# A change to a kernel

A Trainium2 kernel in raw Bass. Each change is traced through the code before it is run; then its result is given, and at the end why.

## The inputs

From the reference program:

~~~python
D_MODEL = 1024
BATCH = 1
SEQ = 256
DEPTH = 2
CHUNK = 64
Q_BLOCK = 128
A_HEADS = 8
A_HEAD_DIM = 64
A_WIDTH = A_HEADS * A_HEAD_DIM
IDX_HEADS = 8
IDX_DIM = 64
TOPK_MAX = 256
B_WIDTH = 512
B_GROUPS = 8
SHORT_CONV = 3
C_WIDTH = 512
POOL_WINDOWS = (2, 4, 8, 16)
C_GROUPS = len(POOL_WINDOWS)
C_GROUP_DIM = C_WIDTH // C_GROUPS
D_HEADS = 8
D_NOPE = 64
D_ROPE = 32
D_V = 64
Q_LORA = 384
KV_LORA = 256
ROPE_BASE = 10000.0
D_FF = 2816
FFN_CONV = 3
LN_EPS = 1e-5
RMS_EPS = 1e-6
DN_ALPHA = (2 * DEPTH) ** 0.25
DN_BETA = (8 * DEPTH) ** -0.25
NEG = -1e30
EVEN_SIZES = (A_WIDTH, A_WIDTH, A_WIDTH, IDX_HEADS * IDX_DIM, IDX_DIM, IDX_HEADS,
              B_WIDTH, B_WIDTH, B_WIDTH)
EVEN_IN = sum(EVEN_SIZES)
EVEN_OUT = A_WIDTH + B_WIDTH
ODD_SIZES = (C_WIDTH, Q_LORA, KV_LORA, D_ROPE)
ODD_IN = sum(ODD_SIZES)
ODD_OUT = C_WIDTH + D_HEADS * D_V
N_EVEN = (DEPTH + 1) // 2
N_ODD = DEPTH // 2
DEPTH_2 = 1
HEAD_DIM = 64
N_HEADS_SB = 8
N_HEADS_FOX = 8
N_HEADS_MOBA = 8
def setup_inputs(seed=0):
    out = dict(first_inputs(seed))
    for name, value in second_inputs(seed + 1).items():
        if name != "x":
            out[name + "_2"] = value
    return out
def setup_inputs(seed=0):
    import zlib
    import numpy as np
    out = dict(_drawn_inputs(seed))
    spreads = {}
    factors = {'ada_b': 3.943,
     'ln_mix_g': 3.239,
     'ln_mix_b': 2.726,
     'ln_ffn_g': 3.396,
     'ln_ffn_b': 3.044,
     'q_norm_g': 8.0,
     'w_uq': 3.067,
     'kv_norm_g': 8.0,
     'norm_mix_2': 4.403,
     'norm_mlp_2': 9.459,
     'norm_final_2': 7.376}
    for name, (base, spread) in spreads.items():
        noise = np.random.default_rng([zlib.crc32(name.encode()), seed]).standard_normal(out[name].shape)
        drawn = base * np.exp(spread * noise) if base else spread * noise
        out[name] = __import__('jax').numpy.asarray(drawn.astype(out[name].dtype))
    for name, factor in factors.items():
        out[name] = (out[name] * factor).astype(out[name].dtype)
    return out
~~~

## The kernel

This version passes the check below. Parts that the changes do not touch are left out, as marked.

~~~python
from contextlib import ExitStack
import numpy as np
import concourse.bass as bass
from concourse import mybir
ALU = mybir.AluOpType
ACT = mybir.ActivationFunctionType
AX = mybir.AxisListType
F32 = mybir.dt.float32
F32R = mybir.dt.float32r
P = 128
S = 256
TT = S // P
D = 1024
KD = D // P
# ... lines 15 to 18 left out
D_FF = 2816
NB_FF = D_FF // P
# ... lines 21 to 40 left out
AC = 512
# ... lines 42 to 83 left out
def build(nc, W, consts, out):
# ... lines 85 to 108 left out
    def ffn_units(f, w_up, nb, half):
        g0 = len(units)
        for b in range(nb):
            if half:
                units.append(dict(name="ffn", width=CHUNKW, src=w_up, c0=(P * b, half + P * b), kind="pair"))
# ... lines 114 to 116 left out
    FFN_G0 = [ffn_units(0, W["ffn_w_up"][0], NB_FF, D_FF)]
# ... lines 118 to 132 left out
    FFN_G0.append(ffn_units(1, W["ffn_w_up"][1], NB_FF, D_FF))
# ... lines 134 to 146 left out
    FFN_NB = [NB_FF, NB_FF, NB_FF2]
    FFN_D0 = [0, NB_FF, 2 * NB_FF]
# ... lines 149 to 175 left out
    for half in range(2):
        turn(("modr", 0, 0, half), half)
    turn(("modc", 0, 1), 2)
    turn(("last", 0), 3)
# ... lines 180 to 183 left out
    for half in range(2):
        turn(("modr", 1, 0, half), half)
# ... lines 186 to 196 left out
    turn(("last", 1), 3)
# ... lines 198 to 210 left out
    turn(("last", 2), 3)
# ... lines 212 to 214 left out
    with ctx:
# ... lines 216 to 222 left out
        rawd = [sb(f"raw_down{i}", [P, D]) for i in range(2)]
        down = sb("down", [P, 2, 2, D], F32R)
# ... lines 225 to 229 left out
        yh = sb("y_hi", [P, KD, S], F32R)
        yl = sb("y_lo", [P, KD, S], F32R)
# ... lines 232 to 280 left out
        acth = [yh[:, i, :] for i in range(2)]
        actl = [yl[:, i, :] for i in range(2)]
# ... lines 283 to 290 left out
        var = small[:, 116:120]
        rstd = small[:, 120:124]
        ssq = small[:, 124:126]
        half_neg = small[:, 216:220]
        ccol = small[:, 128:144].rearrange("p (t h) -> p t h", t=2)
        bfor = small[0:8, 144:145]
        table_scratch = small[:, 152:153]
        fold = small[:, 220:228]
        sqs = small[:, 164:168]
        zrow = accg[:, 0:1344].rearrange("p (t n) -> p t n", t=TT)
        urow = accg[:, 1344:2368].rearrange("p (t n) -> p t n", t=TT)
        bandm = accg[:, 2368:2368 + 4 * N_BAND].rearrange("p (g n) -> p g n", g=4)
        pooled = accg[:, 3008:4032].rearrange("p (g n) -> p g n", g=4)
        qrow = work[:, 1536:2048].rearrange("p (t n) -> p t n", t=TT)
        rt = [work[:, 2048:2176], work[:, 2176:2304]]
        qrot = work[:, 2304:2816].rearrange("p (t n) -> p t n", t=TT)
        krot = work[:, 2816:3072].rearrange("p (t n) -> p t n", t=TT)
        pool_w = ada1[:, 0:512].rearrange("p (g n) -> p g n", g=4)
        qrT = att[:, 1, 0:512].rearrange("p (b t) -> p b t", b=2)
        krT = att[:, 1, 512:768]
        sq_scr = att[:, 1, 768:768 + Q_LORA]
        latn = att[:, 1, 1152:1152 + 1280].rearrange("p (t n) -> p t n", t=TT)
        downf = down[:, :, :, :].rearrange("p a b n -> p (a b n)")
        lat_h = downf[:, 0:1280].rearrange("p (k t) -> p k t", k=5)
        lat_l = downf[:, 1280:2560].rearrange("p (k t) -> p k t", k=5)
        gates = accg[:, :].rearrange("p (k t) -> p k t", k=24)
# ... lines 317 to 322 stand in the diff
        raw_in = [sem(f"raw_in{i}") for i in range(4)]
        rawd_in = [sem(f"rawd_in{i}") for i in range(2)]
        ada_in = [sem(f"ada_in{i}") for i in range(2)]
        mod_in = [sem(f"mod_in{i}") for i in range(2)]
        hi_up, lo_up, hi_dn, lo_dn = sem("hi_up"), sem("lo_up"), sem("hi_dn"), sem("lo_dn")
        down_done = sem("down_done")
        c_in, stage_in, const_in, x_in, ln_in, pw_in, out_done = (sem(n) for n in (
            "c_in", "stage_in", "const_in", "x_in", "ln_in", "pool_w_in", "out_done"))
        grow_in = [sem(f"gate_rows_in{i}") for i in range(2)]
        dve_chain, act_chain, pool_chain = sem("dve_chain"), sem("act_chain"), sem("pool_chain")
        cond_exp, ada_acc = sem("cond_exp"), sem("ada_acc")
        mod_done, mod_row, gate_rows = sem("mod_done"), sem("mod_row"), sem("gate_rows")
        gate_sum, gate_copied = sem("gate_sum"), sem("gate_copied")
        row_ready, h_hi, x_scaled, x_ready = (sem(n) for n in ("row_ready", "h_hi", "x_scaled", "x_ready"))
        h_lo_pool, h_lo_dve = sem("h_lo_pool"), sem("h_lo_dve")
        var_ready, rstd_ready = sem("var_ready"), sem("rstd_ready")
        idx_relu, wi_rows, bg_ready = sem("idx_relu"), sem("wi_rows"), sem("bg_ready")
        max_ready, exp_done, pv_done, o_hi = (sem(n) for n in ("max_ready", "exp_done", "pv_done", "o_hi"))
        cg_ready, yb_hi = sem("cg_ready"), sem("yb_hi")
        tap_done, gate_done, silu_done, prod_done, act_hi, act_lo = (sem(n) for n in (
            "tap_done", "gate_done", "silu_done", "prod_done", "act_hi", "act_lo"))
        lat_sq, lat_norm, lat_hi = sem("lat_sq"), sem("lat_norm"), sem("lat_hi")
        pool_hi, rot_ready, band_in = (sem(n) for n in ("pool_hi", "rot_ready", "band_in"))
        f_log, c_ready = sem("f_log"), sem("c_ready")
        z_ready, soft_log, w_ready = sem("z_ready"), sem("soft_log"), sem("w_ready")
        final_sq, final_gain, out_ready = sem("final_sq"), sem("final_gain"), sem("out_ready")
        gate_ready, mix_ready, mix_hi = sem("gate_ready"), sem("mix_ready"), sem("mix_hi")
        ATT_N = {DSA: 0, MLA: 1, FOX: 2, MOBA: 3, "stick": 4}
        ATT_OUT = {DSA: (yh[:, 0:4, :], yl[:, 0:4, :]), MLA: (yh[:, 4:8, :], yl[:, 4:8, :]),
# ... lines 352 to 370 left out
        class Chain:
# ... lines 372 to 381 left out
            def enter(self, i, first, per):
                self.start = self.base + self.k
                self.base, self.k = i * per + (self.start - first * per), 0
# ... lines 385 to 404 left out
        DONE = {a: [[g for g, part in fill if part == 1] for fill in f] for a, f in FILL.items()}
# ... lines 406 to 415 left out
        SUM_AFTER = [MOD_FFN + NB_FF - 1 + i for i in range(3)]
        MOD_FFN1 = MOD_FFN + NB_FF + 2
# ... lines 418 to 444 left out
        def half_of(layer, j, half):
            return W["ada_w"][layer][AC * half:AC * (half + 1), AC * j:AC * (j + 1)].rearrange("(t p) n -> p t n", p=P)
# ... lines 447 to 450 left out
        def _(sp_):
            def load_unit(g):
# ... lines 453 to 455 left out
                if u["kind"] == "pair":
                    dst = raw[s][:, :].rearrange("p (t a n) -> p t a n", t=KD, a=2)
                    for a in range(2):
                        src = u["src"][:, u["c0"][a]:u["c0"][a] + P].rearrange("(t p) n -> p t n", p=P)
                        sp_.dma_start(dst[:, :, a, :], src).then_inc(landed, 16)
                elif u["kind"] == "heads":
                    nkt, n = u["nkt"], u["n"]
                    for t in range(nkt):
                        dst = raw[s][:, at + t * n:at + (t + 1) * n].rearrange("p (h c) -> p h c", h=u["nh"])
                        src = u["src"][t * P:(t + 1) * P, u["h0"]:u["h0"] + u["nh"], u["c0"]:u["c0"] + u["hc"]]
                        sp_.dma_start(dst, src).then_inc(landed, 16)
                else:
                    nkt, n = u["nkt"], u["n"]
                    dst = raw[s][:, at:at + nkt * n].rearrange("p (t n) -> p t n", t=nkt)
                    src = u["src"][:, u["c0"]:u["c0"] + n].rearrange("(t p) n -> p t n", p=P)
                    m = nkt // 2
                    for a, b in ((0, m), (m, nkt)):
                        sp_.dma_start(dst[:, a:b, :], src[:, a:b, :]).then_inc(landed, 16)
# ... lines 474 to 507 left out
            def load_up(f, b, i, k):
# ... lines 509 to 511 left out
                if u["kind"] == "pair":
                    dst = raw[s][:, :].rearrange("p (t a n) -> p t a n", t=KD, a=2)
                    for a in range(2):
                        src = u["src"][:, bass.ds(b * P + a * D_FF, P)].rearrange("(t p) n -> p t n", p=P)
                        sp_.dma_start(dst[:, :, a, :], src).then_inc(raw_in[s], 16)
                else:
                    dst = raw[s][:, 0:KD * P].rearrange("p (t n) -> p t n", t=KD)
                    for a in range(2):
                        src = u["src"][a * 512:(a + 1) * 512, bass.ds(b * P, P)].rearrange("(t p) n -> p t n", p=P)
                        sp_.dma_start(dst[:, 4 * a:4 * a + 4, :], src).then_inc(raw_in[s], 16)
            def load_down(f, b, k):
                d0 = FFN_D0[f]
                if not (isinstance(b, int) and d0 + b < 2):
                    sp_.wait_ge(lo_dn, b + (d0 - 1))
                sp_.dma_start(rawd[k][:, :], FFN_DOWN[f][bass.ds(b * P, P), :]).then_inc(rawd_in[k], 16)
# ... lines 527 to 551 left out
            sp_.wait_ge(ada_acc, SUM_AFTER[2] + 1)
            sp_.dma_start(pool_w, W["pool_w"][0].rearrange("g c d -> c g d")).then_inc(pw_in, 16)
            for g in range(G_QN[1], G_OO[-1] + 1):
                load_unit(g)
            load_all_ffn(1)
            for g in range(G_F, FFN_G0[2]):
                load_unit(g)
            load_all_ffn(2)
            for tt, c, ready in ((0, slice(0, D), (row_ready, 13)), (1, slice(0, D // 2), (out_ready, 1)),
                                 (1, slice(D // 2, D), (row_ready, 14))):
                sp_.wait_ge(*ready)
                sp_.dma_start(out[0, P * tt:P * (tt + 1), c], xn[:, tt, c]).then_inc(out_done, 16)
            sp_.wait_ge(out_done, 16 * 3)
        raw_loads = [0] * len(raw_in)
        raw_need = []
        for g, u in enumerate(units):
            raw_loads[landing(g)] += 16 * (u["nkt"] if u["kind"] == "heads" else 2)
            raw_need.append(raw_loads[landing(g)])
        @block.gpsimd
        def _(pool):
            def lo_unit(g):
                if g >= NU:
                    return
                pool.wait_ge(hi_up, g + 1)
                w = slice(slot(g), slot(g) + units[g]["width"])
                nc.gpsimd.tensor_tensor(ul[g % 2][:, w], raw[g % 2][:, w], uh[g % 2][:, w].bitcast(F32),
# ... lines 578 to 586 stand in the diff
                nc.gpsimd.tensor_scalar(dst, src, eps, None, ALU.add).then_inc(pool_chain, 1)
                pool.wait_ge(pool_chain, n + 2)
                nc.gpsimd.tensor_tensor(dst, dst, half_neg[:, 0:w], ALU.pow).then_inc(rstd_ready, 1)
            def powers(name, src, eps):
                for tt in range(TT):
                    power(name + (tt,), src(tt), rstd[:, tt:tt + 1], eps)
            def spread(tt):
                return mv[:, tt, 1:2]
            def square(tt):
                return var[:, tt:tt + 1]
            def total(tt):
                return ssq[:, tt:tt + 1]
            def h_low(n):
                for q in range(3):
                    evacuated(pool, ("ht", n, q))
                    pool.wait_ge(h_hi, highs(n, 2 * q + 1))
                    k = slice(2 * q, 2 * q + 2)
                    nc.gpsimd.tensor_tensor(hl[:, k, :], hf[:, k, :], hh[:, k, :].bitcast(F32), ALU.subtract
                                            ).then_inc(h_lo_pool, 1)
            def ffn(f):
                g0, d0, nb = FFN_G0[f], FFN_D0[f], FFN_NB[f]
                w = units[g0]["width"]
                lo_down(d0)
                def body(i, k):
                    b = 2 * i + k
                    s = (g0 + k) % 2
                    pool.wait_ge(hi_up, b + (g0 + 3))
                    nc.gpsimd.tensor_tensor(ul[s][:, 0:w], raw[s][:, 0:w], uh[s][:, 0:w].bitcast(F32),
                                            ALU.subtract).then_inc(lo_up, 1)
                    pool.wait_ge(hi_dn, b + (d0 + 2))
                    nc.gpsimd.tensor_tensor(down[:, 1 - k, 1, :], rawd[1 - k][:, :], down[:, 1 - k, 0, :].bitcast(F32),
                                            ALU.subtract).then_inc(lo_dn, 1)
# ... lines 619 to 622 left out
                lo_down(d0 + nb - 1)
            nc.gpsimd.memset(half_neg, -0.5).then_inc(pool_chain, 1)
            for dst, src in STAGED:
                pool.dma_start(dst, src).then_inc(stage_in, 16)
# ... lines 627 to 642 left out
                lo_unit(g)
            powers(("odd",), spread, LN_EPS)
            h_low(3)
            lo_unit(G_OO[-1] + 2)
            ffn(1)
            lo_unit(G_F + 1)
            powers(("ffn", 1), spread, LN_EPS)
            powers(("rms",), total, D * RMS_EPS)
            h_low(4)
            for g in range(G_F + 2, G_WO[-1] + 2):
                lo_unit(g)
            powers(("out2",), square, RMS_EPS)
            lo_unit(G_WO[-1] + 2)
            h_low(5)
            ffn(2)
            powers(("final",), total, D * RMS_EPS)
        @block.scalar
        def _(act):
            link = Chain(act, act_chain)
            def hi_unit(g):
                if g >= NU:
                    return
                s, w = g % 2, slice(slot(g), slot(g) + units[g]["width"])
                act.wait_ge(raw_in[landing(g)], raw_need[g])
                if before(g) >= 0:
                    act.wait_ge(bank_full[4 + s], before(g) // 2 + 1)
                nc.scalar.activation(uh[s][:, w], raw[s][:, w], ACT.Copy).then_inc(hi_up, 1)
# ... lines 670 to 678 stand in the diff
                    def whole(q):
                        o = full(act, ("ht", n, q))
                        for kt in (2 * q, 2 * q + 1):
                            ins = nc.scalar.activation(hf[:, kt, :], o[:, S * (kt % 2):S * (kt % 2 + 1)], ACT.Identity,
                                                       scale=scale[:, kt:kt + 1], bias=shift[:, kt:kt + 1])
                        ins.then_inc(free(("ht", n, q)), 1)
                    def high(q):
                        evacuated(act, ("ht", n, q))
                        k = slice(2 * q, 2 * q + 2)
                        nc.scalar.activation(hh[:, k, :], hf[:, k, :], ACT.Copy).then_inc(h_hi, 1)
                    whole(1)
                    high(0)
                    high(1)
                    whole(3)
                    high(2)
                    high(3)
                    return
                for q in range(4):
                    o = full(act, ("ht", n, q))
                    if q % 2:
                        evacuated(act, ("ht", n, q))
                    for i in range(2):
                        kt = 2 * q + i
                        dst, src = hh[:, kt, :], o[:, S * i:S * (i + 1)]
                        if shift is None:
                            ins = nc.scalar.activation(dst, src, ACT.Copy, scale=scale[:, kt:kt + 1])
                        else:
                            ins = nc.scalar.activation(dst, src, ACT.Identity, scale=scale[:, kt:kt + 1],
                                                       bias=shift[:, kt:kt + 1])
                        ins.then_inc(h_hi, 1)
            def evac(g, dst, scale=1.0, then=None):
                b = unit_full(act, g)
                nc.scalar.activation(dst, b[:, :].rearrange("p (k t) -> p k t", k=2), ACT.Copy, scale=scale
# ... lines 712 to 727 left out
            def evac_pt(a, h):
# ... lines 729 to 731 left out
                nc.scalar.activation(PT[h % 2], b[:, 0:384], ACT.Copy).then_inc(free(("tr", a, h)), 1)
            def out_high(a, p):
                act.wait_ge(pv_done, att_count(a, 2 * p + 1))
                b = bank[turns["pv", a, p][0]]
                nc.scalar.activation(ATT_OUT[a][0][:, p, :], b[:, 0:256], ACT.Copy).then_inc(o_hi, 1)
            def attention(a, filler):
                first = list(DONE[a][0])
                for h in range(4):
                    exps(a, h)
                    for _ in range(len(first) if h == 3 else DONE_EARLY.get(a, {}).get(h, 0)):
                        filler(first.pop(0))
                for p in range(PAIRS):
                    for h in (2 * p, 2 * p + 1):
                        evac_pt(a, h)
                    if p and a == DSA:
                        out_high(a, p - 1)
                    for g in DONE[a][2 * p + 1]:
                        filler(g)
                    if p and a != DSA:
                        out_high(a, p - 1)
                    if p + 2 < PAIRS:
                        for h in (2 * p + 4, 2 * p + 5):
                            exps(a, h)
                    if p + 1 < PAIRS:
                        for g in DONE[a][2 * p + 2]:
                            filler(g)
                out_high(a, PAIRS - 1)
            def load_rows(a, *srcs):
                for i, src in enumerate(srcs):
                    act.dma_start(lnrow[:, i, :], src.partition_broadcast(P)).then_inc(ln_in, 16)
            def ffn(f, after_blocks=None):
                g0, d0, nb = FFN_G0[f], FFN_D0[f], FFN_NB[f]
                w = units[g0]["width"]
                half = units[g0]["kind"] == "pair"
                act0 = sum(FFN_NB[:f])
                hi_down(d0)
                def body(i, k, fixed):
                    b, s = 2 * i + k, (g0 + k) % 2
                    prod = bank[6][:, S * k:S * (k + 1)]
                    def act_high():
                        nc.scalar.activation(acth[k], prod, ACT.Copy).then_inc(act_hi, 1)
                    act.wait_ge(bank_full[4 + s], i + ((g0 + k) // 2 + 1))
                    if half:
                        cw = conv_w[f]
                        nc.scalar.activation(fv[k], bank[4 + s][:, 0:256], ACT.Copy,
                                             scale=cw[:, bass.ds(b + 2 * 44, 1)])
                        nc.scalar.activation(fg[k], bank[4 + s][:, 256:512], ACT.Copy,
                                             scale=cw[:, bass.ds(b + (2 * 44 + 22), 1)]).then_inc(tap_done, 1)
                    else:
                        nc.scalar.activation(fv[k], bank[4 + s][:, 0:256], ACT.Relu).then_inc(tap_done, 1)
                        act.wait_ge(bank_free[4 + s], i + ((g0 + k) // 2 + 1))
                        act_high()
                    last = fixed and b == nb - 1
                    if last:
                        pass
                    elif fixed:
                        hi_unit(g0 + b + 2)
                    else:
                        act.wait_ge(raw_in[s], i * 32 + (raw_need[g0 + k] + 32))
                        nc.scalar.activation(uh[s][:, 0:w], raw[s][:, 0:w], ACT.Copy).then_inc(hi_up, 1)
                    if half:
                        act.wait_ge(gate_done, b + (act0 + 1))
                        if not (fixed and act0 + b == 0):
                            act.wait_ge(act_lo, b + act0)
                        nc.scalar.activation(prod, fg[k], ACT.Silu).then_inc(silu_done, 1)
                        if f == 0 or b < 3 and fixed:
                            act.wait_ge(ada_acc, b + (MOD_FFN, MOD_FFN1)[f])
                            act.dma_start(ada[1 - k].rearrange("p (t n) -> p t n", t=KD // 2),
                                          ada_half((MOD_FFN, MOD_FFN1)[f] + b + 1) if fixed else
                                          W["ada_w"][1][AC * (1 - k):AC * (2 - k), bass.ds(i * AC + (k - 2) * AC, AC)]
                                          .rearrange("(t p) n -> p t n", p=P)).then_inc(ada_in[1 - k], 16)
                        act.wait_ge(prod_done, b + (act0 + 1))
                        act_high()
                    if last:
                        for i in range(2) if f < 2 else ():
                            act.wait_ge(gate_rows, 2 * f + i + 1)
                            nc.scalar.activation(grow[:, 1, 512 * i:512 * (i + 1)], bank[4 + (g0 + nb - 2 + i) % 2][:, :],
                                                 ACT.Copy).then_inc(gate_copied, 1)
                        hi_unit(g0 + b + 2)
                    elif fixed:
                        hi_down(d0 + b + 1)
                    else:
                        act.wait_ge(rawd_in[1 - k], i * 16 + (16 * ((d0 + k + 1) // 2) + 16))
                        act.wait_ge(down_done, b + d0)
                        nc.scalar.activation(down[:, 1 - k, 0, :], rawd[1 - k][:, :], ACT.Copy).then_inc(hi_dn, 1)
                peeled = 2 if half else 1
# ... lines 818 to 828 left out
            for i, j in enumerate(MOD_PE):
# ... lines 830 to 832 left out
                nc.scalar.activation(accg[0:1, AC * j:AC * (j + 1)], bank[4 + i][0:1, :], ACT.Copy).then_inc(mod_row, 1)
# ... lines 834 to 838 left out
            nc.scalar.activation(wiT, b[64:72, 0:256], ACT.Copy, scale=IDX_SCALE).then_inc(wi_rows, 1)
            nc.scalar.activation(kiT[0:64, :], b[0:64, 0:256], ACT.Copy)
            nc.scalar.activation(kiT[64:128, :], b[64:128, 256:512], ACT.Copy).then_inc(unit_free(G_KI), 1)
            hi_unit(G_KI + 2)
            b = full(act, "wi")
            nc.scalar.activation(wi, b[:, 0:16], ACT.Copy).then_inc(free("wi"), 1)
# ... lines 845 to 852 left out
            def cg(g):
# ... lines 854 to 856 left out
                nc.scalar.activation(cgb[i % 2], b[:, 0:256], ACT.Copy).then_inc(cg_ready, 1)
                hi_unit(g + 2)
            def gated(g):
                act.wait_ge(bg_ready, g - G_BG[0] + 1)
                i = 2 * (g - G_BG[0])
                nc.scalar.activation(yh[:, 4 + i:6 + i, :], bank[4 + g % 2][:, :].rearrange("p (k t) -> p k t", k=2), ACT.Copy
# ... lines 863 to 892 left out
            for g in G_Z:
                n = units[g]["n"]
                b = unit_full(act, g)
                nc.scalar.activation(zrow[:, :, at:at + n], b[:, 0:2 * n].rearrange("p (t n) -> p t n", t=TT),
                                     ACT.Copy).then_inc(unit_free(g), 1)
# ... lines 898 to 912 left out
            for tt in range(TT):
                nc.scalar.activation(latn[:, tt, 0:Q_LORA], zrow[:, tt, 0:Q_LORA], ACT.Copy, scale=rstd[:, tt:tt + 1])
                ins = nc.scalar.activation(latn[:, tt, Q_LORA:640], zrow[:, tt, Q_LORA:640], ACT.Copy,
# ... lines 916 to 918 left out
            for i, (k0, k1) in enumerate(LATENT_BANKS):
                o = full(act, f"latT{i}")
                for kt in range(k0, k1):
                    c = S * (kt - k0)
                    ins = nc.scalar.activation(lat_h[:, kt, :], o[:, c:c + S], ACT.Copy, scale=lat_gain(kt))
# ... lines 924 to 927 left out
            nc.scalar.activation(krT, b[:, 0:256], ACT.Copy).then_inc(free("krT"), 1)
# ... lines 929 to 931 left out
            for i in range(2):
                b = full(act, f"band{i}")
                nc.scalar.activation(pooled[:, 2 * i:2 * i + 2, :], b[:, :].rearrange("p (k t) -> p k t", k=2), ACT.Copy
# ... lines 935 to 942 left out
            for i in range(2):
                b = full(act, f"mix{i}")
                for j in range(2):
                    kt = 2 * i + j
                    ins = nc.scalar.activation(yh[:, kt, :], b[:, S * j:S * (j + 1)], ACT.Copy,
# ... lines 948 to 951 left out
            nc.scalar.activation(qrT, b[:, :].rearrange("p (k t) -> p k t", k=2), ACT.Copy, scale=SCALE_MLA
# ... lines 953 to 1005 left out
            for c in range(4):
# ... lines 1007 to 1014 left out
                nc.scalar.activation(hh[:, 2 * c:2 * c + 2, :], bank[4 + g % 2][:, :].rearrange("p (k t) -> p k t", k=2),
                                     ACT.Copy).then_inc(mix_hi, 1)
# ... lines 1017 to 1030 left out
            for tt, c in ((0, slice(0, D)), (1, slice(D // 2, D))):
                powered(act, ("final", tt))
                act.wait_ge(final_gain, tt + 1)
                nc.scalar.activation(xn[:, tt, c], xn[:, tt, c], ACT.Copy, scale=rstd[:, tt:tt + 1]).then_inc(row_ready, 1)
        @block.tensor
        def _(pe):
# ... lines 1037 to 1043 left out
            def product(o, sh, sl, mh, ml, first, last):
                nc.tensor.matmul(o, sh, mh, start=first, stop=False)
                nc.tensor.matmul(o, sh, ml, start=False, stop=False)
                return nc.tensor.matmul(o, sl, mh, start=False, stop=last)
# ... lines 1048 to 1052 left out
            def unit_cols(g, mh, ml, blocks=(0, P), ready=None, part=None):
# ... lines 1054 to 1056 left out
                for i, c in enumerate(blocks):
                    if part not in (None, i):
                        continue
                    for kt in range(nkt):
# ... lines 1061 to 1066 left out
                        else:
                            mm = product(o[:, S * i:S * (i + 1)], uh[s][:, a], ul[s][:, a], mh[:, kt, :], ml[:, kt, :],
# ... lines 1069 to 1076 left out
            def unit_rows(g, sth, stl, ready=None, order=None, part=None):
# ... lines 1078 to 1080 left out
                for tt in range(TT):
                    if part not in (None, tt):
                        continue
                    for i, kt in enumerate(order):
# ... lines 1085 to 1087 left out
                        c, last = o[:, n * tt:n * (tt + 1)], i == len(order) - 1
# ... lines 1089 to 1091 left out
                        else:
                            mm = product(c, sth[:, kt, t], stl[:, kt, t], uh[s][:, a], ul[s][:, a], i == 0, last)
# ... lines 1094 to 1119 left out
            def second_unit(g, rows=False):
                o, s, w = unit_begin(g), g % 2, units[g].get("n", UC)
                for weight in (uh, ul):
                    if weight is ul:
                        pe.wait_ge(lo_up, g + 1)
                    for i in range(2):
                        c = o[:, w * i:w * (i + 1)] if rows else o[:, S * i:S * (i + 1)]
                        for kt in range(KD):
                            a = slot(g) + kt * w
                            for h in (hh, hl) if weight is uh else (hh,):
                                first, last = kt == 0 and i == 0 and h is hh and weight is uh, weight is ul and kt == KD - 1
                                if rows:
                                    mm = nc.tensor.matmul(c, h[:, kt, P * i:P * (i + 1)], weight[s][:, a:a + w], start=first, stop=last and i == 1)
                                else:
                                    mm = nc.tensor.matmul(c, weight[s][:, a + P * i:a + P * (i + 1)], h[:, kt, :], start=first, stop=last and i == 1)
# ... lines 1135 to 1146 left out
            def first_units(n, gs, rows=False, low_last=False):
# ... lines 1148 to 1173 left out
                for g in gs:
                    for kt in range(KD):
                        h_low_ready(n, kt)
                        for part in parts:
                            if part[0] != g:
                                continue
                            last = kt == KD - 1 and not low_last
                            mm = multiply(part, kt, uh, hl, stop=last and ends(part))
                            if last:
# ... lines 1183 to 1201 left out
            def mod_columns(layer, parts, first=True, js=range(16)):
                name = ("modc", layer, parts[0])
                o = begin(name) if first else bank[turns[name][0]]
# ... lines 1205 to 1226 left out
            def late_rows(f):
                for half in range(2):
                    g = FFN_G0[f] + NB_FF - 2 + half
                    unit_evacuated(pe, g)
                    pe.wait_ge(gate_sum, f + 1)
                    nc.tensor.matmul(bank[4 + g % 2][:, :], ones, accg[:, block_at(f, MOD_BLOCKS - 2 + half)],
                                     start=True, stop=True).then_inc(gate_rows, 1)
            def mod_rows(layer, w):
                for half in range(2):
                    block = 6 * w + 4 + half
                    summed(pe, layer, block)
                    o = begin(("modr", layer, w, half))
                    mm = nc.tensor.matmul(o[:, :], ones, accg[:, block_at(layer, block)], start=True, stop=True)
                    done(mm, ("modr", layer, w, half))
# ... lines 1241 to 1288 left out
                    for h in (2 * p, 2 * p + 1):
                        evacuated(pe, ("tr", a, h))
                    weighted(a, p, PT, ATT_SET[a])
                    if p + 2 < PAIRS:
                        scores(a, p + 2)
            def out_split(a):
                for p in (2, 3):
                    evacuated(pe, ("pv", a, p))
            def ffn(f):
                g0, d0, nb = FFN_G0[f], FFN_D0[f], FFN_NB[f]
                n = units[g0].get("n", UC)
                act0 = sum(FFN_NB[:f])
                def up(i, k):
                    b, s = 2 * i + k, (g0 + k) % 2
                    pe.wait_ge(lo_up, b + (g0 + 1))
                    pe.wait_ge(bank_free[4 + s], i + (g0 + k) // 2)
                    for j, c in enumerate(range(0, n, P)):
                        for kt in range(KD):
                            a, o = slice(kt * n + c, kt * n + c + P), bank[4 + s][:, S * j:S * (j + 1)]
                            mm = product(o, uh[s][:, a], ul[s][:, a], hh[:, kt, :], hl[:, kt, :], kt == 0, kt == KD - 1)
                    mm.then_inc(bank_full[4 + s], 1)
                def downward(i, k, first, last, tts=range(TT)):
                    b = 2 * i + k
                    pe.wait_ge(lo_dn, b + (d0 + 1))
                    pe.wait_ge(act_lo, b + (act0 + 1))
                    for tt in tts:
                        for half in range(2):
# ... lines 1316 to 1323 stand in the diff
                        mm.then_inc(down_done, 1)
                if f < 2:
                    first_units((1, 3)[f], [g0])
                    second_unit(g0 + 1)
                else:
                    first_units(5, [g0, g0 + 1])
                downward(0, 0, True, False)
                end = nb // 2 - 1
                with pe.Fori(1, end if f < 2 else nb // 2) as i:
                    up(i, 0)
                    downward(i - 1, 1, False, False)
                    up(i, 1)
                    downward(i, 0, False, False)
                if f == 2:
# ... lines 1338 to 1348 stand in the diff
            o = begin("cond")
            mm = nc.tensor.transpose(o[:, 0:KD], stage_c, ident[0:KD, 0:KD])
            done(mm, "cond")
            evacuated(pe, "cond")
            for half in range(3):
                mod_half(half)
            pe.wait_ge(stage_in, 16 * len(STAGED))
            o = begin("stage")
            for i, n in enumerate((PCOLS, P, P, 72)):
                mm = nc.tensor.transpose(o[:, P * i:P * i + n], stage[i][0:n, :], ident[0:n, 0:n])
            done(mm, "stage")
            pe.wait_ge(x_in, 16)
            transpose_rows(0, x)
            mod_columns(0, (0,), js=[0, 1, 2, 3, 8, 9, 10, 11])
            mod_half(3)
            mod_columns(0, (0,), first=False, js=[4, 5, 6, 7, 12, 13, 14, 15])
            first_units(0, G_QI[:1], low_last=True)
            unit_cols(G_QI[1], hh, hl)
            unit_cols(G_KI, hh, hl, blocks=(64, 0))
            unit_cols(G_QKV[DSA][0], hh, hl)
            pe.wait_ge(wi_rows, 1)
            o = begin("wi")
            for tt in range(TT):
                mm = nc.tensor.transpose(o[:, 8 * tt:8 * tt + 8], wiT[:, P * tt:P * (tt + 1)], ident[64:72, 64:72])
            done(mm, "wi")
            for g in (G_QI[1], G_KI):
# ... lines 1375 to 1402 left out
            for g in G_EO[:-1]:
                unit_rows(g, yh, yl, order=(4, 5, 6, 7, 0, 1, 2, 3), ready=even_ready)
            last_rows(G_EO[-1], ("last", 0), yh, yl)
# ... lines 1406 to 1476 left out
            def odd_part(g, kts):
                o, s = unit_begin(g) if kts[0] == 0 else bank[4 + g % 2], g % 2
                pe.wait_ge(lo_up, g + 1)
                for kt in kts:
                    odd_low_ready(kt)
                    a = slice(slot(g) + kt * UC, slot(g) + (kt + 1) * UC)
                    for tt in range(TT):
                        t = slice(P * tt, P * (tt + 1))
                        mm = product(o[:, UC * tt:UC * (tt + 1)], yh[:, kt, t], yl[:, kt, t], uh[s][:, a], ul[s][:, a],
# ... lines 1486 to 1499 left out
            for g in G_OO[1:-1]:
                unit_rows(g, yh, yl)
            last_rows(G_OO[-1], ("last", 1), yh, yl)
# ... lines 1503 to 1574 left out
            last_rows(G_WO[-1], ("last", 2), hh, hl)
# ... lines 1576 to 1579 left out
        def _(dve):
            link = Chain(dve, dve_chain)
            V = nc.vector
            def modulation_add(s, kt, q, acc, out_):
                w, dst = ada[s][:, AC * q:AC * (q + 1)], out_ if kt == KD - 1 else acc
                if kt == 0:
                    return V.tensor_scalar(dst, w, cond[:, 0:1], None, ALU.mult)
                return V.scalar_tensor_tensor(dst, w, cond[:, kt:kt + 1], acc, ALU.mult, ALU.add)
# ... lines 1588 to 1615 left out
            def mod_rows(layer, w):
                dve.wait_ge(grow_in[layer], 32 if layer == 0 else 16 * (1 + w))
                for half in range(2):
                    name = ("modr", layer, w, half)
                    o, c = full(dve, name), slice(512 * half, 512 * (half + 1))
                    V.scalar_tensor_tensor(grow[:, w, c], o[:, :], 1.0, grow[:, w, c], ALU.add, ALU.add
                                           ).then_inc(free(name), 1)
                for half in range(2):
                    evacuated(dve, ("modr", layer, w, half))
            def h_columns(n, scale, shift):
                def whole(q):
                    o = full(dve, ("ht", n, q))
                    for i in range(2):
                        kt = 2 * q + i
                        dst, src = hf[:, kt, :], o[:, S * i:S * (i + 1)]
                        if shift is None:
                            ins = V.tensor_scalar(dst, src, scale[:, kt:kt + 1], None, ALU.mult)
                        else:
                            ins = V.tensor_scalar(dst, src, scale[:, kt:kt + 1], shift[:, kt:kt + 1], ALU.mult, ALU.add)
# ... lines 1635 to 1641 left out
                for q in range(4) if n == 0 else (3,):
# ... lines 1643 to 1645 left out
                    V.tensor_tensor(hl[:, k, :], hf[:, k, :], hh[:, k, :].bitcast(F32), ALU.subtract
# ... lines 1647 to 1651 left out
            def layer_norm(name, rows):
                dve.wait_ge(ln_in, 32 * (rows + 1))
                for tt in range(TT):
                    dve.wait_ge(var_ready, POWERS.index(name + (tt,)) + 1)
                    ins = V.scalar_tensor_tensor(x[:, tt, :], x[:, tt, :], mv[:, tt, 0:1], lnrow[:, 0, :],
                                                 ALU.subtract, ALU.mult)
# ... lines 1658 to 1666 left out
            def normalize_rows(name, rows):
                for tt in range(TT):
                    powered(dve, name + (tt,))
                    V.tensor_scalar(x[:, tt, :], x[:, tt, :], mv[:, tt, 0:1], rstd[:, tt:tt + 1], ALU.subtract, ALU.mult
# ... lines 1671 to 1724 left out
            def out_low(a, p):
                dve.wait_ge(o_hi, 4 * ATT_N[a] + p + 1)
                hi, lo = ATT_OUT[a]
                V.tensor_tensor(lo[:, p, :], bank[turns["pv", a, p][0]][:, 0:S], hi[:, p, :].bitcast(F32), ALU.subtract
# ... lines 1729 to 1748 left out
            def mixer_residual(gs, w, last, between=None):
# ... lines 1750 to 1764 left out
                for tt in range(TT):
                    if tt == 0:
                        o, freed = full(dve, last)[:, 0:UC], free(last)
# ... lines 1768 to 1774 left out
                    if tt == 0:
                        evacuated(dve, last)
# ... lines 1777 to 1784 left out
            def ffn(f, after_block=None):
                g0, d0, nb = FFN_G0[f], FFN_D0[f], FFN_NB[f]
                half = units[g0]["kind"] == "pair"
                act0 = sum(FFN_NB[:f])
                mod0 = (MOD_FFN, MOD_FFN1, 0)[f]
                def body(i, k, mod):
                    b, s = 2 * i + k, (g0 + k) % 2
                    prod = bank[6][:, S * k:S * (k + 1)]
                    def tap(j, back):
                        t = (fv[k], fg[k])[j]
                        w = conv_w[f][:, bass.ds(b + ((2 - back) * 44 + 22 * j), 1)]
                        return V.scalar_tensor_tensor(t[:, back:S], bank[4 + s][:, S * j:S * (j + 1) - back], w,
                                                      t[:, back:S], ALU.mult, ALU.add)
                    def modulation(q):
                        ins = modulation_add(k, KD // 2 * k + q, q, bank[7][:, :], accg[:, bass.ds(i * AC, AC)])
                        if q < KD // 2 - 1:
                            return link.mark(ins)
                        ins.then_inc(ada_acc, 1)
                    dve.wait_ge(tap_done, b + (act0 + 1))
                    if half:
                        gate = link.mark(tap(1, 1))
                        value = link.mark(tap(0, 1))
                        link.need(gate)
                        tap(1, 2).then_inc(gate_done, 1)
                        link.need(value)
                        tap(0, 2).then_inc(bank_free[4 + s], 1)
                        if mod:
                            dve.wait_ge(ada_in[k], i * 16 + 16 * (mod0 // 2 + 1))
                            dve.wait_ge(ada_acc, b + mod0)
                            step = modulation(0)
                        dve.wait_ge(silu_done, b + (act0 + 1))
                        dve.wait_ge(bank_free[4 + s], i + ((g0 + k) // 2 + 1))
                        V.tensor_tensor(prod, fv[k], prod, ALU.mult).then_inc(prod_done, 1)
                        if mod:
                            link.need(step)
                            step = modulation(1)
                    else:
                        V.tensor_tensor(prod, bank[4 + s][:, 0:S], fv[k], ALU.mult).then_inc(bank_free[4 + s], 1)
                    dve.wait_ge(act_hi, b + (act0 + 1))
                    V.tensor_tensor(actl[k], prod, acth[k].bitcast(F32), ALU.subtract).then_inc(act_lo, 1)
                    if mod:
                        for q in (2, 3):
                            link.need(step)
                            step = modulation(q)
                per = 2 * (5, 2, 0)[f]
                peeled = (2, 2, 1)[f]
                for b in range(2 * peeled):
                    body(b // 2, b % 2, f < 2)
                    if after_block and b < 4:
                        after_block(b)
                    if f < 2 and b == 3:
                        rows_ = accg[0:1, 0:2 * AC]
                        dve.wait_ge(grow_in[f], 32)
                        summed(dve, f, MOD_BLOCKS - 1)
                        V.scalar_tensor_tensor(rows_, rows_, 1.0, grow[0:1, 1, :], ALU.add, ALU.add).then_inc(gate_sum, 1)
                with dve.Fori(peeled, nb // 2 - 1) as i:
                    link.enter(i, peeled, per)
                    for k in range(2):
                        body(i, k, f == 0)
                link.leave(nb // 2 - 1 - peeled, per)
                for k in range(2):
                    body(nb // 2 - 1, k, f == 0 and k == 0)
                chunks = [(tt, i) for tt in range(TT) for i in range(2)]
                def product_full(j):
                    if j < 3:
                        full(dve, ("acc", f, j))
                    else:
                        dve.wait_ge(down_done, d0 + nb)
                    return bank[j]
# ... lines 1854 to 1935 left out
            def gate(i):
# ... lines 1937 to 1942 left out
                V.tensor_tensor(yl[:, 4 + 2 * i:6 + 2 * i, :], o, yh[:, 4 + 2 * i:6 + 2 * i, :].bitcast(F32),
                                ALU.subtract).then_inc(unit_free(g), 1)
# ... lines 1945 to 1956 left out
            mixer_residual(G_EO, 0, ("last", 0), lambda j: [modulation_half(a, bank[7][:, :]) for a in SUM_EVEN[j:j + 1]])
# ... lines 1958 to 1972 left out
            def rotate(src, dst, heads, tt):
# ... lines 1974 to 1979 left out
                link(V.tensor_tensor(dst[:, :, 0:16], a, b, ALU.subtract))
                link(V.tensor_tensor(a, x2, cos, ALU.mult))
                link(V.tensor_tensor(b, x1, sin, ALU.mult))
                return V.tensor_tensor(dst[:, :, 16:32], a, b, ALU.add)
            for i, (k0, k1) in enumerate(LATENT_BANKS):
                dve.wait_ge(lat_hi, i + 1)
                for kt in range(k0, k1):
                    c = S * (kt - k0)
                    ins = V.scalar_tensor_tensor(lat_l[:, kt, :], bank[turns[f"latT{i}"][0]][:, c:c + S], lat_gain(kt),
                                                 lat_h[:, kt, :].bitcast(F32), ALU.mult, ALU.subtract)
# ... lines 1990 to 2006 left out
            for kt in range(4):
# ... lines 2008 to 2010 left out
                ins = V.scalar_tensor_tensor(yl[:, kt, :], b[:, c:c + S], pool_scale[:, kt:kt + 1],
                                             yh[:, kt, :].bitcast(F32), ALU.mult, ALU.subtract)
# ... lines 2013 to 2015 left out
            mixer_residual(G_OO, 0, ("last", 1))
# ... lines 2017 to 2027 left out
            link(V.scalar_tensor_tensor(f_t[2], f_t[0], 0.0, f_t[1], ALU.min, ALU.subtract))
# ... lines 2029 to 2035 left out
            for p in range(PAIRS):
# ... lines 2037 to 2048 left out
                for h in heads:
# ... lines 2050 to 2052 left out
                    V.tensor_tensor(wT[h % 2], zm[h % 2], o[:, 0:384], ALU.subtract).then_inc(free(("sfx", h)), 1)
# ... lines 2054 to 2056 left out
            for c in range(4):
                for i, n in enumerate(BRANCHES):
# ... lines 2059 to 2070 left out
                    else:
                        V.tensor_tensor(o, mixed, o, ALU.add).then_inc(mix_ready, 1)
                        dve.wait_ge(mix_hi, c + 1)
                        V.tensor_tensor(hl[:, 2 * c:2 * c + 2, :], o, hh[:, 2 * c:2 * c + 2, :].bitcast(F32), ALU.subtract
                                        ).then_inc(unit_free(g), 1)
            mixer_residual(G_WO, None, ("last", 2))
# ... lines 2077 to 2109 left out
~~~

## The check

Each version is built for the chip and then run in the instruction-level simulator with its race detector on. The run must end, and the outputs must be finite and agree with the reference within bounds. A version can fail by a data race, a semaphore race, a deadlock, NaN or inf, wrong values, a read of memory that it has not written, or a refusal by the build. The simulator fills memory that was never written with NaN and refuses most reads of bytes that still belong to an earlier tile. The race detector takes semaphore waits and drains, with what follows from them, as order. Queue order serves between TensorE's matmuls and transposes, except in the row-tile case below; on another engine it does not order a compute instruction's write after an earlier compute instruction's read, whatever the distance. It also counts as data races, when nothing orders them, two engines on one PSUM bank and 32-partition quadrant, reads included; two matmuls from different row tiles of one tiling mode into one bank and quadrant; and two Pool instructions in which different Q7 cores both read or both write the same 16 partitions, the cores being counted from each operand's start partition. A wait on an engine's compute instruction covers its earlier compute instructions. Most reads of SBUF or PSUM bytes last written under another tensor's name are refused, padding included.

## Change 1, to the kernel above

~~~diff
--- before.py
+++ after.py
@@ -317,6 +317,12 @@
         o_h = [yh[:, 0:4, :], yh[:, 4:8, :], downf[:, 0:1024].rearrange("p (k t) -> p k t", k=4)]
         o_l = [yl[:, 0:4, :], yl[:, 4:8, :], downf[:, 1024:2048].rearrange("p (k t) -> p k t", k=4)]
         f_t = [hf[0:8, i, :] for i in range(4)]
+        spare_h, spare_l = (a[:, 4:8, :].rearrange("p k t -> p (k t)") for a in (yh, yl))
+        SPARE = [sum((NB_FF, NB_FF)[:f + 1]) - 1 for f in range(2)]
+        def down_home(d):
+            if d in SPARE:
+                return spare_h, spare_l
+            return down[:, d % 2, 0, :], down[:, d % 2, 1, :]
         bank = [ctx.enter_context(nc.psum_tensor(f"bank{i}", [P, 512], F32)) for i in range(8)]
         bank_full = [sem(f"bank_full{i}") for i in range(8)]
         bank_free = [sem(f"bank_free{i}") for i in range(8)]
@@ -578,9 +584,8 @@
                                         ALU.subtract).then_inc(lo_up, 1)
             def lo_down(d):
                 pool.wait_ge(hi_dn, d + 1)
-                s = d % 2
-                nc.gpsimd.tensor_tensor(down[:, s, 1, :], rawd[s][:, :], down[:, s, 0, :].bitcast(F32),
-                                        ALU.subtract).then_inc(lo_dn, 1)
+                hi, lo = down_home(d)
+                nc.gpsimd.tensor_tensor(lo, rawd[d % 2][:, :], hi.bitcast(F32), ALU.subtract).then_inc(lo_dn, 1)
             def power(name, src, dst, eps):
                 n, w = POWERS.index(name), dst.shape[1]
                 pool.wait_ge(var_ready, n + 1)
@@ -670,9 +675,9 @@
             def hi_down(d):
                 s = d % 2
                 act.wait_ge(rawd_in[s], 16 * (d // 2 + 1))
-                if d >= 2:
+                if d >= 2 and d not in SPARE:
                     act.wait_ge(down_done, d - 1)
-                nc.scalar.activation(down[:, s, 0, :], rawd[s][:, :], ACT.Copy).then_inc(hi_dn, 1)
+                nc.scalar.activation(down_home(d)[0], rawd[s][:, :], ACT.Copy).then_inc(hi_dn, 1)
             def h_high(n, columns, scale, shift):
                 evacuated(act, columns)
                 if n == 0:
@@ -1316,8 +1321,9 @@
                             if first:
                                 begin(("acc", f, 2 * tt + half))
                             t, c = slice(P * tt, P * (tt + 1)), slice(512 * half, 512 * (half + 1))
-                            mm = product(bank[2 * tt + half][:, :], acth[k][:, t], actl[k][:, t],
-                                         down[:, k, 0, c], down[:, k, 1, c], first, last)
+                            hi, lo = down_home(d0 + b) if last and f < 2 else (down[:, k, 0, :], down[:, k, 1, :])
+                            mm = product(bank[2 * tt + half][:, :], acth[k][:, t], actl[k][:, t], hi[:, c], lo[:, c],
+                                         first, last)
                             if last and (tt, half) != (1, 1):
                                 done(mm, ("acc", f, 2 * tt + half))
                     if tts[-1] == TT - 1:
@@ -1338,11 +1344,12 @@
                     downward(end, 1, False, True)
                     return
                 up(end, 0)
-                downward(end - 1, 1, False, False)
                 up(end, 1)
+                downward(end - 1, 1, False, False, (0,))
                 downward(end, 0, False, False, (0,))
                 late_rows(f)
                 downward(end, 1, False, True, (0,))
+                downward(end - 1, 1, False, False, (1,))
                 downward(end, 0, False, False, (1,))
                 downward(end, 1, False, True, (1,))
             pe.wait_ge(c_in, 32)
~~~

### Trace

Step 1. The hunks, in order.
- Hunk 1 adds `spare_h`, `spare_l` (yh and yl, rows 4 to 7, flattened to 1024 columns), `SPARE = [21, 43]` and `down_home(d)`.
- Hunk 2: Pool `lo_down` takes its hi and lo operands from `down_home`. It still reads `rawd[d % 2]` and increments `lo_dn`.
- Hunk 3: ScalarE `hi_down` writes to `down_home(d)[0]` and skips the `down_done >= d - 1` wait for d = 21 and 43.
- Hunk 4: PE `downward` reads the down weights from `down_home(d0 + b)` when `last and f < 2`.
- Hunk 5: the PE tail for f < 2. `up(end, 1)` moves ahead of `downward(end - 1, 1)`, and that downward is split into tt 0 (before) and tt 1 (after the tt 0 part of the last block).

Step 2. Numbers and shapes. `NB_FF` = 2816 / 128 = 22, so SPARE[0] = 22 - 1 = 21 and SPARE[1] = 44 - 1 = 43. `yh` is [P, 8, 256], so rows 4:8 give 4 * 256 = 1024 = D elements, the width of `rawd`. Both are F32R like `down`, so `hi.bitcast(F32)` and the matmul slices `hi[:, c]` keep the old dtype and a 512-column width. Pool touches only SBUF here. The shapes are legal.

Step 3. Does the spare area collide with activations? `acth = [yh[:, i, :] for i in range(2)]` and `actl` on yl use rows 0 and 1 only; the spare uses rows 4 to 7. The PE's earlier readers of yh rows 4 to 7 are the output projections (among them `unit_rows(g, yh, yl, ...)`, `last_rows`). The even ones' PE instructions precede all of ffn 0 on the PE and the odd ones' all of ffn 1, and ScalarE reaches `hi_down(21)` and `hi_down(43)` only after many `bank_full` waits on later matmuls. Disjoint bytes, and the reuse is ordered.

Step 4. Writers and readers of d = 21. ScalarE body b = 20 ends with `hi_down(d0 + b + 1)` = `hi_down(21)` if it is a fixed body; Pool ends with `lo_down(d0 + nb - 1)` = `lo_down(21)`. PE block 21 is called with last True, waits `lo_dn >= 22`, and reads the same home. The lines holding the ScalarE and Pool loop bounds are left out, so the fixed status of body 20 is not visible, though `last = fixed and b == nb - 1` shows that b = 21 is fixed. For f = 2, d runs from 44, outside SPARE, and the `f < 2` test agrees.

Step 5. The PE tail for f = 0, end = 10. The Fori runs i = 1 to 9. First trip: up 2, down 1, up 3, down 2. Middle trip i = 5: up 10, down 9, up 11, down 10. Last trip i = 9: up 18, down 17, up 19, down 18. Old tail: up 20, down 19, up 21, down 20 (tt 0), late_rows, down 21 (tt 0), down 20 (tt 1), down 21 (tt 1). New tail: up 20, up 21, down 19 (tt 0), down 20 (tt 0), late_rows, down 21 (tt 0), down 19 (tt 1), down 20 (tt 1), down 21 (tt 1).

Step 6. Can the new order deadlock? `up(10, 1)` needs `lo_up >= 22 + g0` (unit g0 + 21) and the bank freed by block 19. The first comes from ScalarE and Pool work done at b = 19; the second from DVE `tap(0, 2)` of block 19. Neither needs down 19. `hi_down(20)` needs `down_done >= 19`, which is down 18 in the loop. `hi_down(21)` now needs only `rawd_in`, and that load waits `lo_dn >= 20`, met by Pool's d = 19. Down 21 (tt 0) needs `act_lo >= 22` and `lo_dn >= 22`, which need no later PE work. No cycle appears.

Step 7. `down_done` increments only where `tts[-1] == TT - 1`, so blocks 19, 20, 21 give 20, 21, 22 in that order in the tt 1 pass. In ffn 1, `hi_down(22)` waits for 21 (block 20 finished with slot 0) and `hi_down(23)` waits for 22. Weight slot 1 keeps block 19 until its tt 1 pass, because d = 21 went to the spare. The weights are safe.

Step 8. Question: are the activations of block 19 kept equally long? Block 19 has k = 1 and reads `acth[1]` and `actl[1]`. Block 21 also has k = 1, and its `act_high` writes `acth[k]`, that is `acth[1]`. The diff gives no second home to `acth` or `actl`.

Step 9. What ScalarE waits on before writing `acth[1]` for block 21:
- `act.wait_ge(bank_full[4 + s], ...)`, incremented by up 21. In the old order up 21 followed down 19 on the PE, so this wait covered the reads. In the new order up 21 precedes both halves of down 19.
- `hi_down(21)` at the end of body 20 used to wait `down_done >= 20`, exactly down 19. Hunk 3 removes it.
- `gate_done`, `act_lo`, `prod_done`: DVE increments. DVE in body 21 waits `tap_done`, `silu_done`, its own `dve_chain` and `bank_free`, and `act_hi`; none comes from the PE after up 21.
- `hi_unit(g0 + 22)` in body 20 waits `bank_full` of up 20 and a load.

The modulation waits (`ada_in`, `ada_acc`) concern DMA and DVE. `gate_rows` is waited on only after `act_high` in the last body, and late_rows is later than down 19 (tt 0) anyway.

Step 10. Down 19 (tt 0) therefore reads `acth[1][:, 0:128]` on the PE while ScalarE may write `acth[1]` for block 21, with no semaphore path from the read to the write. DVE's write of `actl[1]` (`V.tensor_tensor(actl[k], prod, ...)`) has the same gap. The engines are independent streams ordered only by semaphores, as the Trainium skill's architecture overview says. This is a write-after-read race on SBUF.

Step 11. The tt 1 half is worse in value. Down 21 (tt 0) waits `act_lo >= 22`, so block 21's activations are already in slot 1. Down 19 (tt 1) follows it and reads `acth[1][:, 128:256]`: block 21's activations against block 19's weights. Rows 128 to 255 lose block 19's product and gain a foreign one, on every schedule. The write is ordered before this read, so this half alone gives wrong values rather than a race. The same happens in ffn 1.

Step 12. PSUM: `first` is False throughout the tail, the groups of banks 0 and 1 stay open until block 21's tt 0 pass and those of banks 2 and 3 until its tt 1 pass, and `done` for banks 0 and 1 is raised in block 21's tt 0 pass, by which time blocks 19 and 20 have added their tt 0 parts. This part holds.

Step 13. Ranking. Two faults share one cause: `acth` and `actl` have two slots while block 19's reads moved past block 21's start. The race on the tt 0 half is unordered on every schedule, and the detector meets it during ffn 0, before outputs are compared. The wrong sums in tt 1 would show only at the end. The forecast is a data race, with wrong values behind it.

Verdict before the run: it fails with a data race (chance of passing: 3 in 100).

### Result

The version failed with a data race.

~~~text
RaceCondition: Single-core race (core 0)
WRITE(y_hi) without proper synchronization with prior op READ(y_hi) which is PE instruction #2362, but this WRITE is only synchronized with PE instructions through #2357.
Prior Instruction I-3957 :  PE Matmult out=[dt.float32@bank1_set:[[512, 128], [1, 512]]] in=[dt.float32r@down_set+3584:[[4096, 128], [1, 512]], dt.float32r@y_hi_set+256:[[2048, 128], [1, 128]]] start_tensor_calc=False stop_tensor_calc=False tile_size=(128, 128) tile_position=(0, 0) 
Current Instruction I-1355 : ACT Activation wait:S[prod_done]>=22 out=[dt.float32r@y_hi_set+256:[[2048, 128], [1, 256]]] in=[dt.float32@bank6_set+256:[[512, 128], [1, 256]], 0, 1, 0] func=ActivationFunctionType.Copy  update:S[act_hi]++1
~~~

## Trying a fix

Steps 8 to 10 found it: PE #2362 reads `y_hi+256`, that is `acth[1]`, with `down+3584`, block 19's low half in bank1. ACT's `prod_done>=22` write is block 21's, ordered only through #2357. Block 21 needs its own `acth` and `actl` rows, which also cures step 11.

~~~diff
--- before.py
+++ after.py
@@ -279,6 +279,6 @@
         fv = [work[:, 512 * i:512 * i + 256] for i in range(2)]
         fg = [work[:, 512 * i + 256:512 * i + 512] for i in range(2)]
-        acth = [yh[:, i, :] for i in range(2)]
-        actl = [yl[:, i, :] for i in range(2)]
+        acth = [yh[:, i, :] for i in range(3)]
+        actl = [yl[:, i, :] for i in range(3)]
         smax = small[:, 0:16].rearrange("p (h t) -> p h t", t=2)
         sbias = small[:, 16:32].rearrange("p (h t) -> p h t", t=2)
@@ -775,5 +775,6 @@
                     prod = bank[6][:, S * k:S * (k + 1)]
                     def act_high():
-                        nc.scalar.activation(acth[k], prod, ACT.Copy).then_inc(act_hi, 1)
+                        r = 2 if f < 2 and fixed and b == nb - 1 else k
+                        nc.scalar.activation(acth[r], prod, ACT.Copy).then_inc(act_hi, 1)
                     act.wait_ge(bank_full[4 + s], i + ((g0 + k) // 2 + 1))
                     if half:
@@ -1323,5 +1324,6 @@
                             t, c = slice(P * tt, P * (tt + 1)), slice(512 * half, 512 * (half + 1))
                             hi, lo = down_home(d0 + b) if last and f < 2 else (down[:, k, 0, :], down[:, k, 1, :])
-                            mm = product(bank[2 * tt + half][:, :], acth[k][:, t], actl[k][:, t], hi[:, c], lo[:, c],
+                            r = 2 if last and f < 2 else k
+                            mm = product(bank[2 * tt + half][:, :], acth[r][:, t], actl[r][:, t], hi[:, c], lo[:, c],
                                          first, last)
                             if last and (tt, half) != (1, 1):
@@ -1829,5 +1831,6 @@
                         V.tensor_tensor(prod, bank[4 + s][:, 0:S], fv[k], ALU.mult).then_inc(bank_free[4 + s], 1)
                     dve.wait_ge(act_hi, b + (act0 + 1))
-                    V.tensor_tensor(actl[k], prod, acth[k].bitcast(F32), ALU.subtract).then_inc(act_lo, 1)
+                    r = 2 if f < 2 and isinstance(b, int) and b == nb - 1 else k
+                    V.tensor_tensor(actl[r], prod, acth[r].bitcast(F32), ALU.subtract).then_inc(act_lo, 1)
                     if mod:
                         for q in (2, 3):
~~~

Block 21 now writes and reads row 2 of `yh` and `yl`, so both halves of block 19 keep row 1. Every engine picks row 2 for the same block, and semaphore counts stay the same. Rows 4 to 7 hold the spare weights, and the printed readers of row 2 end before the FFN. The remaining risk is a left-out alias of row 2 or a left-out order on the spare rows. Chance of passing: 85 in 100.

The patched version passed the check.

The patched version passed in the simulator and was not run on a chip. The patch cures the fault: ScalarE, DVE and PE all use row 2 for blocks 21 of ffn 0 and ffn 1. It adds no wait and keeps the spare weights and the new PE order; it gives up one more row of `yh` and `yl`. The pass turned up no conflict with left-out lines over that row.

## Why change 1 failed

The Trainium skill's architecture overview gives the rule: engines are ordered only by semaphores. Before the change two waits protected slot 1 of `acth` and `actl`: `bank_full` of up 21, which PE issued after down 19, and `down_done` >= 20 in `hi_down(21)`. The new order emptied the first and `d not in SPARE` removed the second.

A chip would be harmed too (not run): the tt 1 half gives wrong sums whatever the timing.

The trace in hindsight. Steps 8 to 10 decided it: two `acth` slots, and no wait that covers down 19. Recounted: SPARE 21 and 43, the loop 1 to 9, `down_done` 20, 21, 22. The failing run confirms the race of the tt 0 half in ffn 0. The wrong values of step 11 follow from the code but were not shown by that run; the patched version does not have them. Step 4 left the fixed status of body 20 open because those lines are left out. It matters: the branch for a body that is not fixed still waits for `down_done` >= 20 at b = 20, which comes after down 19. Step 9's `hi_unit` wait relied on the left-out helper `before`. The report settles both, because it finds ScalarE's write for block 21 unordered after down 19.

To carry over. When a consumer is moved past a later producer step, check every operand of that consumer whose slot the later step may reuse; a spare buffer for one operand protects only that operand. When a wait is removed, list every write-after-read order that it supplied, for other buffers too.
